# A change to a kernel

A Trainium2 kernel in raw Bass. Each change is traced through the code before it is run; then its result is given, and at the end why.

## The inputs

From the reference program:

~~~python
D_MODEL = 1024
BATCH = 1
SEQ = 256
DEPTH = 1
HEAD_DIM = 64
N_MOBA_HEADS = 8
N_FOX_HEADS = 8
MOBA_WIDTH = N_MOBA_HEADS * HEAD_DIM
FOX_WIDTH = N_FOX_HEADS * HEAD_DIM
MOBA_BLOCK = 256
MOBA_TOPK = 3
Q_CHUNK = 128
ROPE_THETA = 500000.0
ROPE_DIM = HEAD_DIM // 4
D_FF = 11 * D_MODEL // 4
CONV_WIDTH = 3
NORM_EPS = 1e-6
N_BRANCH = 2
NEG_INF = -1e30
IN_SPLITS = (MOBA_WIDTH, MOBA_WIDTH, MOBA_WIDTH, FOX_WIDTH, FOX_WIDTH, FOX_WIDTH, N_FOX_HEADS, N_BRANCH * D_MODEL)
IN_COLS = sum(IN_SPLITS)
HG_HEADS = 4
HG_DK = 128
HG_DV = 128
HG_WIDTH = HG_HEADS * HG_DV
SA_HEADS = 4
SA_DH = 64
SA_WIDTH = SA_HEADS * SA_DH
MEM_HEADS = 4
MEM_DH = 64
MEM_WIDTH = MEM_HEADS * MEM_DH
MIX_WIDTH = HG_WIDTH + SA_WIDTH + MEM_WIDTH
IDX_HEADS = 8
IDX_DH = 64
TOPK_MAX = 256
N_MEM = 256
D_FF_2 = -(-8 * D_MODEL // (3 * 256)) * 256
CHUNK = 64
Q_BLOCK = 128
EPS = 1e-6
IN_WIDTH = sum(IN_SIZES)
f32 = jnp.float32
_drawn_inputs = setup_inputs
def setup_inputs(seed=0):
    out = dict(first_inputs(seed))
    for name, value in second_inputs(seed + 1).items():
        if name != "x":
            out[name + "_2"] = value
    return out
def setup_inputs(seed=0):
    import zlib
    import numpy as np
    out = dict(_drawn_inputs(seed))
    spreads = {}
    factors = {'attn_norm_g': 3.549,
     'b_gate': 2.778,
     'moba_q_norm_g': 8.0,
     'moba_k_norm_g': 8.0,
     'fox_q_norm_g': 7.358,
     'fox_k_norm_g': 8.0,
     'ffn_norm_g': 3.018,
     'ffn_conv_b': 3.978,
     'norm_mix_2': 3.853,
     'norm_mem_2': 26.456,
     'norm_ffn_2': 13.374,
     'hg_out_gain_2': 24.698,
     'sa_q_gain_2': 193.725,
     'sa_k_gain_2': 182.107,
     'mem_q_gain_2': 27.622,
     'mem_k_gain_2': 34.664}
    for name, (base, spread) in spreads.items():
        noise = np.random.default_rng([zlib.crc32(name.encode()), seed]).standard_normal(out[name].shape)
        drawn = base * np.exp(spread * noise) if base else spread * noise
        out[name] = __import__('jax').numpy.asarray(drawn.astype(out[name].dtype))
    for name, factor in factors.items():
        out[name] = (out[name] * factor).astype(out[name].dtype)
    return out
~~~

## The kernel

This version passes the check below. Parts that the changes do not touch are left out, as marked.

~~~python
import numpy as np
from contextlib import ExitStack
import concourse.bass as bass
from concourse import mybir
from concourse.alu_op_type import AluOpType as ALU
ACT = mybir.ActivationFunctionType
AX = mybir.AxisListType
F32 = mybir.dt.float32
F32R = mybir.dt.float32r
P = 128
D = 1024
S = 256
T = S // P
# ... lines 14 to 16 left out
FT = DFF // P
CK = 2
PART = 2
PER = 4 * PART
CN = 512
RAW, SPLIT = 4, 8
FG = (0, 412, 824, 1234, 1646, 2056)
PAIRS = DFF // CN
# ... lines 25 to 36 left out
C_E8 = C_T8 + P
C_CS = C_E8 + P
C_END = C_CS + T * 16
# ... lines 40 to 274 left out
class Count:
    def __init__(self, known, sem):
        self.known, self.now, self.seen, self.sem, self.loop = known, {}, {}, sem, None
    def mark(self, ins, family, step, i=0):
# ... lines 279 to 282 left out
        if (family, step) not in self.seen:
# ... lines 284 to 286 left out
        else:
            base, per = self.seen[family, step]
            assert isinstance(i, int) and n == base + per * i, (family, step, n, base, per, i)
    def value(self, family, step, i=0):
        family = family.replace("free", "full")
        if self.known and (family, step) not in self.known:
            raise KeyError((family, step))
        base, per = self.known.get((family, step), (1, 0))
        return base + i * per if per else base
    def at(self, family, step, i=0):
        return self.sem(family), self.value(family, step, i)
    def enter(self):
        self.loop = (dict(self.now), [])
    def leave(self, times):
        was, steps = self.loop
        per = {f: n - was.get(f, 0) for f, n in self.now.items()}
        for f, s in steps:
            self.seen[f, s][1] = per[f]
        for f in self.now:
            self.now[f] = was.get(f, 0) + per[f] * times
        self.loop = None
def program(nc, dram, out, known):
# ... lines 309 to 311 left out
    def sem(name):
        if name not in sems:
            sems[name] = ctx.enter_context(nc.semaphore("s_" + name.replace(" ", "_")))
        return sems[name]
    cnt = Count(known, sem)
    done, at = cnt.mark, cnt.at
    with ctx:
        def sb(name, shape, dt=F32, where=ctx):
            return where.enter_context(nc.sbuf_tensor("b_" + name, shape, dt))
        raw = sb("raw", [P, RAW, CK, CN])
        whi = sb("whi", [P, SPLIT, CK, CN], F32R)
        wlo = sb("wlo", [P, SPLIT, CK, CN], F32R)
# ... lines 324 to 331 left out
        cst = sb("cst", [P, C_END])
        gain = sb("gain", [P, D])
        xn = sb("xn", [P, T, D])
# ... lines 335 to 342 left out
        rs = sb("rs", [P, 16 + 2 * len(NORMS)])
# ... lines 344 to 351 left out
        rp = sb("rp", [P, 4, T, 8, 8])
# ... lines 353 to 361 left out
        PT = [sb("PT", [P, 384], where=a1), rp.rearrange("p a t h d -> p (a t h d)")[:, 0:384]]
# ... lines 363 to 369 left out
        ones = rp.rearrange("p a t h d -> p (a t h d)")
        a1.close()
        a2 = ExitStack()
        ahi = sb("ahi", [P, FT, S], F32R, where=a2)
        alo = sb("alo", [P, FT, S], F32R, where=a2)
        y = sb("y", [P, 4, S], where=a2)
# ... lines 376 to 381 stand in the diff
        lflo = sb("lflo", [P, T, 512], F32R, where=a4)
        a4.close()
        logf = sb("logf", [P, T, 512], where=a3)
        vh = sb("vh", [P, T, 512], where=a3)
        hqT = sb("hqT", [P, 4, S], where=a3)
        hkT = sb("hkT", [P, 4, S], where=a3)
# ... lines 388 to 405 left out
        abs_q = xn[:, :, 512:1024]
# ... lines 407 to 413 left out
        PT2 = [xn[:, i, 512:1024] for i in range(2)]
        a3.close()
        acc = [[ctx.enter_context(nc.psum_tensor(f"acc{p}{t}", [P, 512], F32)) for t in range(T)] for p in range(2)]
        XX = ctx.enter_context(nc.psum_tensor("banks", [P, 4, 512], F32))
        X = [XX[:, n, :] for n in range(4)]
        ident = cst[:, C_ID:C_ID + P]
        NORMED = {"mkv": "mem", "qa": "x1", "ka": "x1", "wo1_0": "merged", "wo1_1": "merged", "s1": "ffn1",
# ... lines 421 to 426 stand in the diff
            c = 16 + 2 * NORMS.index(k)
            return slice(c, c + 2) if t is None else slice(c + t, c + t + 1)
        def first_head(g):
            return (20, 22, 16, 18)[g - 8] if g >= 8 else 2 * g
        def whole(g):
            return g in (8, 9)
        def pair_probs(g, i):
            if g >= 8:
                return Sm2[(g + 1) % 2][i]
            return Sm[i][:, :] if g % 2 else xn[:, i, 0:384]
# ... lines 437 to 441 left out
        def moved(name, t, i=0):
            return sem(f"acc{groups[name]['idx'] % 2}{t} free"), groups[name]["idx"] // 2 + 1 + i
        def leave(ins, name, t, i=0):
            done(ins, f"acc{groups[name]['idx'] % 2}{t} free", name, i)
        def sums(eng, name, t, i=0):
            g = groups[name]
            if t == 0:
                eng.wait_ge(sem("tile 0 summed"), g["idx"] + 1 + 2 * i)
            else:
                eng.wait_ge(sem("chunk used"), g["last"] + 1 + PER * i)
            return acc[g["idx"] % 2][t]
# ... lines 453 to 463 left out
        def _(pe):
            def claim(bank, step, i=0):
                v = cnt.value(f"bank{bank} full", step, i) - 1
                if not isinstance(v, int) or v > 0:
                    pe.wait_ge(sem(f"bank{bank} free"), v)
            def full(ins, bank, step, i=0):
                done(ins, f"bank{bank} full", step, i)
            def chunk(name, c, t, i=0):
                g = groups[name]
                hi, lo = lhs_of[g["lhs"]]
                p, turn, cols = g["idx"] % 2, g["idx"] // 2, g["n"]
                n = g["at"][c]
                nk = min(CK, g["kt"] - c * CK)
                if t == 0:
                    pe.wait_ge(sem("lo ready"), n + 1 + PER * i)
# ... lines 479 to 485 stand in the diff
                    pe.wait_ge(*(at(f"bank{OUT_BANK[2 * c]} free", f"out {2 * c}T") if c < 2 else
# ... lines 487 to 492 stand in the diff
                    first, last = n == g["first"] and k == 0, n == g["last"] and k == nk - 1
                    nc.tensor.matmul(o, a, wh, start=first, stop=False)
                    nc.tensor.matmul(o, b, wh, start=False, stop=False)
                    mm = nc.tensor.matmul(o, a, wl, start=False, stop=last)
                if t == T - 1:
                    mm.then_inc(sem("chunk used"), 1)
                elif n == g["last"]:
                    mm.then_inc(sem("tile 0 summed"), 1)
            def gemm(name, c=None, i=0):
                lastc = len(groups[name]["at"]) - 1
                for c in range(lastc + 1) if c is None else range(PART * c, min(PART * (c + 1), lastc + 1)):
                    for t in range(T):
                        chunk(name, c, t, i)
            def norm_T(k, b, tiles=range(T)):
                src = memx if k == "mem" else xn
                for t in tiles:
                    pe.wait_ge(*((sem(f"mem {t} {b} in"), 16) if k == "mem" else at("tokens scaled", f"{k} {t} {b}")))
                    claim(2 * t + b, f"{k}T")
                    for c in range(4):
                        mm = nc.tensor.transpose(X[2 * t + b][:, c * P:(c + 1) * P],
                                                 src[:, t, (4 * b + c) * P:(4 * b + c + 1) * P], ident)
                    full(mm, 2 * t + b, f"{k}T")
            def tok_T(src, step, ready, banks, blocks=4, first=0):
                pe.wait_ge(*ready)
                for b in range(0, blocks, 2):
                    bank = banks[b // 2]
                    claim(bank, step)
                    for c in range(2):
                        for t in range(T):
                            cols = slice((first + b + c) * P, (first + b + c + 1) * P)
                            mm = nc.tensor.transpose(X[bank][:, c * S + t * P:c * S + (t + 1) * P], src[:, t, cols],
                                                     ident)
                    full(mm, bank, step)
            def pair_scores(g):
# ... lines 527 to 535 left out
                rows = (slice(0, 64), slice(64, P))
                for t, c0, c1 in ((1, 0, S), (0, S, S + P)):
                    mm = [nc.tensor.matmul(X[i][:, c0:c1], qT[n][r, b, t * P:(t + 1) * P], kT[n][r, b, 0:c1 - c0],
                                           start=True, stop=not n) for i, r in enumerate(rows)]
                    if n:
                        mm = [nc.tensor.matmul(X[i][:, c0:c1], pick[r, 2 * b + i, :], c8[r, 0:c1 - c0],
# ... lines 542 to 544 left out
            def pair_T(g):
                pe.wait_ge(*at("probs ready", f"{g}"))
                for i in range(2):
                    claim(2 + i, f"probs {g}")
                    for c, to in enumerate((1, 2, 0)):
                        mm = nc.tensor.transpose(X[2 + i][:, to * P:(to + 1) * P],
                                                 pair_probs(g, i)[:, c * P:(c + 1) * P], ident)
                    full(mm, 2 + i, f"probs {g}")
            def pair_pv(g):
                for i in range(2):
                    pe.wait_ge(*at(f"bank{2 + i} free", f"probs {g}"))
                if g % 4 == 0:
                    pe.wait_ge(*moved("vb" if g else "va", 1))
# ... lines 558 to 562 left out
                for i in range(2):
                    mm = nc.tensor.matmul(o[i][:, P:S], v[i][:, 1, :], PT[i][:, S:S + P], start=False, stop=True)
                full(mm, 2, f"pv {g}")
            def mixed_scores(g):
# ... lines 567 to 572 left out
                rows, b = (slice(0, 64), slice(64, P)), g % 2
                q, k = (mqT[:, b], mkT[:, b]) if whole(g) else (sqkT[:, b], sqkT[:, 2 + b])
                for t, c0, n in pair_parts(g):
                    mm = [nc.tensor.matmul(X[i][:, c0:c0 + n], q[r, t * P:(t + 1) * P], k[r, 0:n], start=True, stop=True)
# ... lines 577 to 579 left out
            def mixed_T(g):
                pe.wait_ge(*at("mixed ready", f"{g}"))
                for i in range(2):
                    claim(2 + i, f"probs {g}")
                    for c, to in enumerate((0, 2, 1, 3) if whole(g) else (1, 2, 0)):
                        mm = nc.tensor.transpose(X[2 + i][:, to * P:(to + 1) * P],
                                                 pair_probs(g, i)[:, c * P:(c + 1) * P], ident)
                    full(mm, 2 + i, f"probs {g}")
            def mixed_pv(g):
                for i in range(2):
                    pe.wait_ge(*at(f"bank{2 + i} free", f"probs {g}"))
                for start, step in ((10, "sviq"), (8, "mkv")):
                    if g == start:
                        pe.wait_ge(*moved(step, 1))
                claim(2, f"pv {g}")
                o = [X[2][64 * i:64 * i + 64, :] for i in range(2)]
                h = 2 * (g % 2)
                v = [(mv if whole(g) else sv)[:, :, (h + i) * DH:(h + i + 1) * DH] for i in range(2)]
                c0 = 0 if whole(g) else P
                for i in range(2):
                    nc.tensor.matmul(o[i][:, 0:S], v[i][:, 0, :], PT2[i][:, 0:S], start=True, stop=False)
# ... lines 601 to 641 stand in the diff
            def act_T(i=0, short=""):
                for t in range(T):
                    pe.wait_ge(*(moved("s2", t) if short else moved("u2_0", t, i)))
                for b in range(1 if short else 2):
                    claim(b, f"a2{short}T", i)
                    for c in range(2):
                        for t in range(T):
                            mm = nc.tensor.transpose(X[b][:, c * S + t * P:c * S + (t + 1) * P],
                                                     utok[:, t, (2 * b + c) * P:(2 * b + c + 1) * P], ident)
                    full(mm, b, f"a2{short}T", i)
            def ffn2():
# ... lines 653 to 655 left out
                with pe.Fori(0, PAIRS - 1) as i:
                    cnt.enter()
# ... lines 658 to 677 left out
            def gain_column():
                pe.wait_ge(sem("mem gain row in"), 16)
                nc.tensor.transpose(acc[1][0][:, 0:KT], memg, ident[0:KT, 0:KT]).then_inc(sem("mem gain turned"), 1)
# ... lines 681 to 683 left out
            def merged_T(c, tiles=range(T)):
                for t in tiles:
# ... lines 686 to 688 left out
                    for b in range(4):
                        mm = nc.tensor.transpose(X[bank][:, b * P:(b + 1) * P],
# ... lines 691 to 727 left out
            def index(p):
                rows = (slice(0, 64), slice(64, P))
# ... lines 730 to 733 left out
                for t, c0, n in ((1, 0, S), (0, S, P)):
                    mm = [nc.tensor.matmul(X[i][:, c0:c0 + n], iqT[r, p, t * P:(t + 1) * P], ikT[r, 0:n],
# ... lines 736 to 738 left out
            def turn(name):
                src, banks, _ = TURN2[name]
                if name == "iq":
                    pe.wait_ge(*moved("iqb", 1))
                ready = {"hk": ("hgrn k", "0"), "hq": ("hgrn q", "0")}.get(name, ("heads ready", name))
                tok_T(src, f"{name}T", moved("sviq", 1) if name == "iq" else at(*ready), banks, 2 * len(banks))
                if name == "iq":
                    claim(2, "ikT")
                    for t in range(T):
                        mm = nc.tensor.transpose(X[2][:, t * P:(t + 1) * P], ikk[:, t, :], ident)
                    full(mm, 2, "ikT")
            def hgrn_decay(u):
                h, t = u // 2, u % 2
                pe.wait_ge(*at("log f split", "0"))
# ... lines 753 to 776 left out
            def hgrn_out(h):
                pe.wait_ge(*moved("hi", 1))
# ... lines 779 to 811 left out
        def _(sp):
# ... lines 813 to 884 left out
            for c in range(2):
                for t in range(T):
                    sp.wait_ge(*moved(f"d2_{c}", t))
# ... lines 888 to 891 left out
        def _(act):
            A = nc.scalar.activation
            act.dma_start(ident, dram["consts"][:, C_ID:C_ID + P]).then_inc(sem("identity in"), 16)
            act.dma_start(memg, dram["norm_mem_2"][0, :].rearrange("(k p) -> k p", p=P)).then_inc(sem("mem gain row in"), 16)
            nc.scalar.preload_act_table_set("natural_log_exp_and_others")
            def row(dst, name, family):
                act.dma_start(dst, dram[name][0, :].partition_broadcast(P)).then_inc(sem(family), 16)
            nxt = [0]
            def hi_one(n, i=0):
                c = chunks[n]
                if n > 0:
                    act.wait_ge(sem(f"raw {n % RAW} in"), 16 * (n // RAW + 1) + 16 * (PER // RAW) * i)
                if n in groups["s1"]["at"] + groups["s2"]["at"]:
                    act.wait_ge(sem(f"first rows {n % RAW} in"), 16 if n <= groups["s1"]["last"] else 32)
                if n >= SPLIT:
                    act.wait_ge(sem("chunk used"), n - SPLIT + 1 + PER * i)
                if c["w"] == "w_mem_kv_2":
                    for k in range(c["nk"]):
                        if n == 0:
                            act.wait_ge(sem("first rows in" if k == 0 else "raw 0 in"), 16)
                        ins = A(whi[:, n % SPLIT, k, 0:c["n"]], raw[:, n % RAW, k, 0:c["n"]], ACT.Copy,
                                scale=gcol[:, c["row"] // P + k:c["row"] // P + k + 1])
                else:
                    ins = A(whi[:, n % SPLIT, 0:c["nk"], 0:c["n"]], raw[:, n % RAW, 0:c["nk"], 0:c["n"]], ACT.Copy)
                ins.then_inc(sem("hi ready"), 1)
            def hi_to(n):
                while nxt[0] <= min(n, len(chunks) - 1):
                    hi_one(nxt[0])
                    nxt[0] += 1
# ... lines 921 to 937 left out
            def scaled(dst, a, func, k, t):
                return A(dst, a, func, scale=rs[:, rstd(k, t)])
# ... lines 940 to 955 left out
            def next_gain(k, name):
                act.wait_ge(*at("tokens scaled", f"{k} 1 1"))
                row(gain[:, :], name, "gain in")
            def heads_in(name, src, sqs, k, n=512, tiles=range(T)):
                last = {"qa": "mk", "ka": "qa", "qb": "ka", "kb": "qb", "mq": None, "sqk": "mq"}.get(name)
                if last and 0 in tiles:
                    act.wait_ge(*at("head squares", last))
# ... lines 963 to 968 left out
            def turned(dst, step, banks):
                columns = {"qb": (0, 0), "kb": (1, 1), "sqk": (2, 3), "mq": (4,)}.get(step)
                for n, b in enumerate(banks):
                    act.wait_ge(*at(f"bank{b} full", f"{step}T"))
                    block = X[b].rearrange("p (c t) -> p c t", t=S)
                    if columns:
                        act.wait_ge(*at("bank0 free", "vecT"))
# ... lines 976 to 996 left out
            def mixed_exps(g):
                act.wait_ge(*at("max ready", f"{g}"))
                if g == 8:
                    act.wait_ge(*at("tokens scaled", "x2 1 1"))
                elif g == 9:
                    act.wait_ge(*at("bank1 full", "index 3"))
                for i in range(2):
                    pr, j = pair_probs(g, i), first_head(g) + i
                    for t, c0, n in pair_parts(g):
                        src = X[i][:, c0:c0 + n] if whole(g) else pr[:, c0:c0 + n]
# ... lines 1007 to 1012 left out
            def mixed_scaled(g):
                act.wait_ge(*at("sum inverted", f"{g}"))
                for i in range(2):
                    pr, j = pair_probs(g, i), first_head(g) + i
                    for t, c0, n in pair_parts(g):
                        ins = A(pr[:, c0:c0 + n], pr[:, c0:c0 + n], ACT.Copy, scale=rc[:, j, t:t + 1])
# ... lines 1019 to 1023 left out
                    act.wait_ge(*at(f"bank{2 + i} full", f"probs {g}"))
                    done(A(PT2[i][:, 0:n], X[2 + i][:, 0:n], ACT.Copy), f"bank{2 + i} free", f"probs {g}")
            def mixed_pv_out(g):
                act.wait_ge(*at("bank2 full", f"pv {g}"))
                act.wait_ge(*at("index summed", "7"))
                done(A(ohi[:, pair_block(g), :], X[2][:, 0:S], ACT.Copy), "out hi", f"{g}")
# ... lines 1030 to 1090 stand in the diff
                first = groups["g2_0"]["first"]
                def gate_in(i=0, short=""):
                    name, n = ("s2", REST) if short else ("g2_0", CN)
                    if not short:
                        v = cnt.value("gate weighted", "2", i) - 1
                        act.wait_ge(sem("gate weighted"), v if known else 1)
                    for t in range(T):
                        a = sums(act, name, t, i)
                        scaled(gtok[:, t, 0:n], a[:, 0:n], ACT.Copy, "ffn2", t)
                        ins = scaled(ltok[:, t, 0:n], a[:, 0:n], ACT.Abs, "ffn2", t)
                        if short:
                            done(ins, "short gate in", f"{t}")
                        else:
                            leave(ins, name, t, i)
                def gate_log(i=0, short=""):
                    n = REST if short else CN
                    act.wait_ge(*(at("short gate in", "1") if short else moved("g2_0", 1, i)))
                    done(A(ltok[:, :, 0:n], ltok[:, :, 0:n], ACT.Exp, scale=-1.0), "gate exp", f"2{short}", i)
                    act.wait_ge(*at("gate exp", f"2{short}", i))
                    done(A(ltok[:, :, 0:n], ltok[:, :, 0:n], ACT.Ln, bias=1.0), "gate ln", f"2{short}", i)
                def sigmoid(i=0, short=""):
                    n = REST if short else CN
                    act.wait_ge(*at("gate log", f"2{short}", i))
                    done(A(etok[:, :, 0:n], etok[:, :, 0:n], ACT.Exp), "gate sigmoid", f"2{short}", i)
                def act_hi(i=0, short=""):
                    for b in range(1 if short else 2):
                        act.wait_ge(*at(f"bank{b} full", f"a2{short}T", i))
                        dst = ahi[:, FT - 2:FT, :] if short else ahi[:, bass.ds(4 * i + 2 * b, 2), :]
                        done(A(dst, X[b].rearrange("p (c t) -> p c t", t=S), ACT.Copy), "act hi", f"2{short} {b}", i)
# ... lines 1120 to 1142 left out
            def log_one_plus(name, buf):
                act.wait_ge(*moved(name, 1))
# ... lines 1145 to 1156 left out
            for kind, n, *rest in ORDER1["act"]:
# ... lines 1158 to 1167 left out
                elif kind == "decay sums":
                    act.wait_ge(*at("bank3 full", "decay sums"))
                    act.wait_ge(sem("decay rows cleared"), 1)
# ... lines 1171 to 1185 left out
                elif kind == "vectors":
                    act.wait_ge(*at("bank0 full", "vecT"))
# ... lines 1188 to 1192 left out
                elif kind == "gate log":
# ... lines 1194 to 1199 left out
                    cols = gates[:, :, gate_cols(g)]
                    part = sq[:, :, 0:cols.shape[2]]
                    act.wait_ge(*moved(n, 0))
# ... lines 1203 to 1208 left out
                elif kind == "mix":
                    cols = gates[:, :, gate_cols(n)]
# ... lines 1211 to 1335 left out
        def _(dve):
            V = nc.vector
            nxt = [0]
            def lo_one(n, i=0):
                c = chunks[n]
                dve.wait_ge(sem("hi ready"), n + 1 + PER * i)
                if c["w"] == "w_mem_kv_2":
                    for k in range(c["nk"]):
                        ins = V.scalar_tensor_tensor(wlo[:, n % SPLIT, k, 0:c["n"]], raw[:, n % RAW, k, 0:c["n"]],
                                                     gcol[:, c["row"] // P + k:c["row"] // P + k + 1],
                                                     whi[:, n % SPLIT, k, 0:c["n"]].bitcast(F32), ALU.mult, ALU.subtract)
                else:
                    ins = V.tensor_tensor(wlo[:, n % SPLIT, 0:c["nk"], 0:c["n"]], raw[:, n % RAW, 0:c["nk"], 0:c["n"]],
                                          whi[:, n % SPLIT, 0:c["nk"], 0:c["n"]].bitcast(F32), ALU.subtract)
                ins.then_inc(sem("lo ready"), 1)
            def lo_to(n):
                while nxt[0] <= min(n, len(chunks) - 1):
                    lo_one(nxt[0])
                    nxt[0] += 1
# ... lines 1355 to 1382 left out
            def residual(name, t):
                c = int(name[-1])
                a = sums(dve, name, t)
                cols = x[:, t, c * CN:(c + 1) * CN]
                leave(V.tensor_tensor(cols, a[:, :], cols, ALU.add), name, t)
            def norm_step(kind, k, *rest):
# ... lines 1389 to 1393 left out
                elif kind == "norm gain":
                    c, t = rest
                    ready = (sem("last gain in"), 16) if k == "ffn2" else gain_at({"ffn1": 2, "x2": 3}[k])
# ... lines 1397 to 1401 left out
            def head_squares(step, sqs, heads, width=DH, name=None):
                dve.wait_ge(*moved(name or step, 1))
# ... lines 1404 to 1409 left out
            def head_norm(step, src, heads, gains, width=DH, rope=False):
# ... lines 1411 to 1418 left out
                dve.wait_ge(*at("heads scaled", step))
                if step == "mk":
                    dve.wait_ge(sem("small in"), 16 * 4)
                for n, (h0, h1, g) in enumerate(gains):
                    part = view[:, :, h0:h1, :]
                    b = g.unsqueeze(1).unsqueeze(1).to_broadcast([P, T, h1 - h0, width])
                    ins = V.tensor_tensor(part, part, b, ALU.mult)
# ... lines 1426 to 1455 left out
            def mixed_max(g):
# ... lines 1457 to 1459 left out
                for i in range(2):
                    dve.wait_ge(*at(f"bank{i} full", f"scores {g}"))
                    pr, j = pair_probs(g, i), first_head(g) + i
                    if whole(g):
                        done(V.tensor_reduce(mx[:, j, :], X[i].rearrange("p (t n) -> p t n", t=T), AX.X, ALU.max),
                             "row max", f"{g} {i}")
                        continue
                    for t, c0, n in pair_parts(g):
                        ins = V.tensor_tensor_reduce(out=pr[:, c0:c0 + n], in0=X[i][:, c0:c0 + n],
                                                     in1=madd[:, c0:c0 + n], scale=1.0, scalar=FLOOR,
# ... lines 1470 to 1473 left out
                done(V.tensor_scalar(nm[:, two, :], mx[:, two, :], -DH ** -0.5, None, ALU.mult), "max ready", f"{g}")
            def mixed_divide(g):
                two = slice(first_head(g), first_head(g) + 2)
                for i in range(2):
                    dve.wait_ge(*(at(f"bank{i} free", f"scores {g}") if whole(g) else at("exps ready", f"{g}")))
                done(V.reciprocal(rc[:, two, :], sm[:, two, :]), "sum inverted", f"{g}")
            def mixed_low(g):
                dve.wait_ge(*at("out hi", f"{g}"))
# ... lines 1482 to 1490 stand in the diff
                        blk = FT - 2 if short else 4 * i + 2 * b
                        for lag in (1, 2):
                            for c in range(2):
                                step = f"{m}{short} {b} {c}"
# ... lines 1495 to 1537 stand in the diff
                first = groups["g2_0"]["first"]
                def gate_log(i=0, short=""):
                    n = REST if short else CN
                    dve.wait_ge(*at("gate ln", f"2{short}", i))
                    done(V.scalar_tensor_tensor(etok[:, :, 0:n], gtok[:, :, 0:n], 0.0, ltok[:, :, 0:n], ALU.min,
                                                ALU.subtract), "gate log", f"2{short}", i)
                def weigh(i=0, short=""):
                    n = REST if short else CN
                    dve.wait_ge(*at("gate sigmoid", f"2{short}", i))
                    done(V.tensor_tensor(etok[:, :, 0:n], gtok[:, :, 0:n], etok[:, :, 0:n], ALU.mult), "gate weighted",
                         f"2{short}", i)
                def product(i=0, short=""):
                    name, cols = ("s2", SHORT["u2"]) if short else ("u2_0", slice(0, CN))
                    n = cols.stop - cols.start
                    dve.wait_ge(*at("gate weighted", f"2{short}", i))
                    if not short:
                        for b in range(2):
                            v = cnt.value(f"bank{b} full", "a2T", i) - 1
                            dve.wait_ge(sem(f"bank{b} full"), v if known else 1)
                    for t in range(T):
                        a = sums(dve, name, t, i)
                        leave(V.scalar_tensor_tensor(utok[:, t, 0:n], a[:, cols], rs[:, rstd("ffn2", t)],
                                                     etok[:, t, 0:n], ALU.mult, ALU.mult), name, t, i)
                def act_lo(i=0, short=""):
                    for b in range(1 if short else 2):
                        dve.wait_ge(*at("act hi", f"2{short} {b}", i))
                        blks = slice(FT - 2, FT) if short else bass.ds(4 * i + 2 * b, 2)
                        done(V.tensor_tensor(alo[:, blks, :], X[b].rearrange("p (c t) -> p c t", t=S),
                                             ahi[:, blks, :].bitcast(F32), ALU.subtract), f"bank{b} free",
                             f"a2{short}T", i)
# ... lines 1568 to 1596 left out
            def merge(c, t):
                dve.wait_ge(*mixed((3 + c) * CN))
# ... lines 1599 to 1601 left out
            def merged(c, t):
                dve.wait_ge(*moved(f"brb{c}", t))
                dve.wait_ge(*moved(f"bra{c}", t))
                cols = xn[:, t, c * CN:(c + 1) * CN]
# ... lines 1606 to 1611 left out
            for kind, n, *rest in ORDER1["dve"]:
# ... lines 1613 to 1625 left out
                elif kind == "decay sums":
                    dve.wait_ge(*at("decay hi", "0"))
                    for row in (32, 96):
                        ins = V.scalar_tensor_tensor(c8[row:row + 8, :], X[3][0:8, 0:S], -1.0,
# ... lines 1630 to 1637 left out
                elif kind == "sums" and n == "fg0":
                    dve.wait_ge(sem("gate bias in"), 16)
                    bias = gates[:, 0, gate_cols(0)]
                    for t in reversed(range(T)):
                        a = sums(dve, n, t)
                        cols = gates[:, t, gate_cols(0)]
# ... lines 1644 to 1646 left out
                    dve.wait_ge(*moved("fg0", 0))
# ... lines 1648 to 1667 left out
                elif kind == "sums" and n[:3] == "bra":
                    c = int(n[3:])
                    dve.wait_ge(*mixed((c + 1) * CN))
# ... lines 1671 to 1692 left out
            def index(p):
                for i in range(2):
                    h = 2 * p + i
                    dve.wait_ge(*at(f"bank{i} free", f"index {p}"))
                    for t, c in halves:
                        if h == 0:
                            ins = V.tensor_scalar(sco[:, c], rel[0][:, c], iw[:, t, h:h + 1], None, ALU.mult)
                        else:
                            if t == 1:
                                dve.wait_ge(*at("index summed", f"{h - 1}"))
                            ins = V.scalar_tensor_tensor(sco[:, c], rel[i][:, c], iw[:, t, h:h + 1], sco[:, c],
# ... lines 1704 to 1723 left out
            def decayed(u):
# ... lines 1725 to 1736 left out
                if t == 0:
                    ins = V.tensor_tensor(kx[:, :], dec[:, 0, :], k, ALU.mult)
                else:
                    ins = V.tensor_tensor(qx[:, :], dec[:, 7, :], q, ALU.mult)
# ... lines 1741 to 1823 left out
        def _(pool):
            G = nc.gpsimd
            G.memset(ones, 1.0).then_inc(sem("ones set"), 1)
            def rope(name):
# ... lines 1828 to 1835 left out
                for n, (a, b) in enumerate(((x1, cos), (x2, sin), (x2, cos), (x1, sin))):
                    ins = G.tensor_tensor(rp[:, n], a, b, ALU.mult)
# ... lines 1838 to 1856 left out
def build(nc, known):
    dram = {n: nc.dram_tensor(f"in_{n}", s, F32, kind="ExternalInput").ap() for n, s in SHAPES.items()}
# ... lines 1859 to 1865 left out
    known = build(core(), {})
# ... lines 1867 to 1872 left out
~~~

## The check

Each version is built for the chip and then run in the instruction-level simulator with its race detector on. The run must end, and the outputs must be finite and agree with the reference within bounds. A version can fail by a data race, a semaphore race, a deadlock, NaN or inf, wrong values, a read of memory that it has not written, or a refusal by the build. The simulator fills memory that was never written with NaN and refuses most reads of bytes that still belong to an earlier tile.

## Change 1, to the kernel above

~~~diff
--- before.py
+++ after.py
@@ -376,6 +376,9 @@
         e = sb("e", [P, 4, S], where=a2)
         lg = sb("lg", [P, 4, S], where=a2)
         gtok, utok = xn[:, :, 0:CN], xn[:, :, CN:2 * CN]
+        gT = xn[:, 0, :].rearrange("p (c t) -> p c t", t=S)
+        scales = rp.rearrange("p a t h d -> p (a t h d)")[:, 0:S]
+        diagonal = rp.rearrange("p a t h d -> p (a t h d)")[:, S:2 * S].rearrange("p (t n) -> p t n", t=T)
         etok, ltok = [b.rearrange("p c t -> p (c t)").rearrange("p (t n) -> p t n", t=T) for b in (e, lg)]
         a2.close()
         a3, a4 = ExitStack(), ExitStack()
@@ -421,6 +424,7 @@
                   "hf": "x2", "hq": "x2", "s2": "ffn2"}
         SHORT = {"u1": slice(0, REST), "g1": slice(REST, 2 * REST), "g2": slice(0, REST), "u2": slice(REST, 2 * REST)}
         SUMMED = {"ffn1": "wo1_", "x2": "d1_", "ffn2": "wo2_"}
+        FEATURE_MAJOR = ("s1", "g1", "u1")
         SIDE = {"mem": (ohi, olo), "x1": (hhi, hlo), "ffn1": (ohi, olo), "x2": (hhi, hlo), "ffn2": (hhi, hlo)}
         lhs_of = {"h": (hhi, hlo), "o": (ohi, olo), "act": (ahi, alo)}
         def rstd(k, t=None):
@@ -479,7 +483,8 @@
                 if n == g["first"] and turn > 0:
                     pe.wait_ge(sem(f"acc{p}{t} free"), turn + i)
                 if name in NORMED:
-                    pe.wait_ge(*at(f"bank{2 * t + c // PART} free", f"{NORMED[name]}T"))
+                    for tile in range(T) if name[:2] in FEATURE_MAJOR else (t,):
+                        pe.wait_ge(*at(f"bank{2 * tile + c // PART} free", f"{NORMED[name]}T"))
                 if t == 0 and name[:2] == "br":
                     pe.wait_ge(*at("bank2 free", f"pv {g['k0'] + 2 * c + 1}"))
                 if t == 0 and name[:2] == "wo" and g["lhs"] == "o":
@@ -487,6 +492,16 @@
                                  at("bank2 free", ("pv 11", "pv 9")[c - 2])))
                 for k in range(nk):
                     kk = g["k0"] + c * CK + k
+                    if name[:2] in FEATURE_MAJOR:
+                        for j in range(2):
+                            cols = slice((2 * t + j) * P, (2 * t + j + 1) * P)
+                            wh, wl = whi[:, n % SPLIT, k, cols], wlo[:, n % SPLIT, k, cols]
+                            o = acc[p][t][:, j * S:(j + 1) * S]
+                            first, last = n == g["first"] and k == j == 0, n == g["last"] and k == nk - 1 and j == 1
+                            nc.tensor.matmul(o, wh, hi[:, kk, :], start=first, stop=False)
+                            nc.tensor.matmul(o, wh, lo[:, kk, :], start=False, stop=False)
+                            mm = nc.tensor.matmul(o, wl, hi[:, kk, :], start=False, stop=last)
+                        continue
                     a, b = hi[:, kk, t * P:(t + 1) * P], lo[:, kk, t * P:(t + 1) * P]
                     wh, wl = whi[:, n % SPLIT, k, 0:cols], wlo[:, n % SPLIT, k, 0:cols]
                     o = acc[p][t][:, 0:cols]
@@ -601,41 +616,27 @@
                 for i in range(2):
                     mm = nc.tensor.matmul(o[i][:, c0:S], v[i][:, 1, :], PT2[i][:, S:S + S - c0], start=False, stop=True)
                 full(mm, 2, f"pv {g}")
-            def ffn_T(m, which, i=0, short=""):
-                src, base = (gtok, 0) if which == "g" else (utok, 2)
+            def scale_rows():
+                pe.wait_ge(*at("scale diagonal", "ffn1"))
+                claim(0, "scale rows")
                 for t in range(T):
-                    pe.wait_ge(*(moved(f"s{m}", t) if short else moved(f"{which}{m}_0", t, i)))
-                for b in range(1 if short else 2):
-                    step = f"{which}{m}{short}T"
-                    claim(base + b, step, i)
-                    for c in range(2):
-                        for t in range(T):
-                            mm = nc.tensor.transpose(X[base + b][:, c * S + t * P:c * S + (t + 1) * P],
-                                                     src[:, t, (2 * b + c) * P:(2 * b + c + 1) * P], ident)
-                    full(mm, base + b, step, i)
+                    mm = nc.tensor.matmul(X[0][:, t * P:(t + 1) * P], cst[:, C_E8:C_E8 + P], diagonal[:, t, :],
+                                          start=True, stop=True)
+                full(mm, 0, "scale rows")
             def ffn1():
                 gemm("g1_0", 0)
-                ffn_T(1, "g", short="s")
+                scale_rows()
                 gemm("g1_0", 1)
-                ffn_T(1, "u", short="s")
-                def pair(i, last):
-                    gemm("u1_0", 0, i)
-                    ffn_T(1, "g", i)
-                    gemm("u1_0", 1, i)
-                    if not last:
-                        gemm("g1_0", 0, i + 1)
-                    else:
-                        pe.wait_ge(*at("act split", "1", 0))
-                        gemm("d1_0", 0)
-                    ffn_T(1, "u", i)
-                    if not last:
-                        gemm("g1_0", 1, i + 1)
                 with pe.Fori(0, PAIRS - 1) as i:
                     cnt.enter()
-                    pair(i, False)
+                    gemm("u1_0", 0, i)
+                    gemm("u1_0", 1, i)
+                    gemm("g1_0", 0, i + 1)
+                    gemm("g1_0", 1, i + 1)
                 cnt.leave(PAIRS - 1)
-                pair(PAIRS - 1, True)
-                for c in range(1, -(-FT // (CK * PART))):
+                gemm("u1_0", 0, PAIRS - 1)
+                gemm("u1_0", 1, PAIRS - 1)
+                for c in range(-(-FT // (CK * PART))):
                     if c < PAIRS:
                         pe.wait_ge(*at("act split", "1", c))
                     gemm("d1_0", c)
@@ -1030,61 +1031,59 @@
             def ffn1():
                 m = 1
                 first = groups[f"g{m}_0"]["first"]
-                def move(which, i=0, short=""):
-                    name, cols = (f"s{m}", SHORT[f"{which}{m}"]) if short else (f"{which}{m}_0", slice(0, CN))
-                    n = cols.stop - cols.start
-                    dst, base = (gtok, 0) if which == "g" else (utok, 2)
-                    for t in range(T):
-                        a = sums(act, name, t, i)
-                        if not short and t == 0:
-                            for b in range(base, base + 2):
-                                v = cnt.value(f"bank{b} full", f"{which}{m}T", i) - 1
-                                act.wait_ge(sem(f"bank{b} full"), v if known else 1)
-                        ins = scaled(dst[:, t, 0:n], a[:, cols], ACT.Copy, f"ffn{m}", t)
-                        if not short or which == "u":
-                            leave(ins, name, t, i)
                 def gate_in(i=0, short=""):
                     v = cnt.value("act split", f"{m}{short}", i) - 1
                     if not isinstance(v, int) or v > 0:
                         act.wait_ge(sem("act split"), v)
                     for b in range(1 if short else 2):
-                        act.wait_ge(*at(f"bank{b} full", f"g{m}{short}T", i))
+                        act.wait_ge(*(moved(f"s{m}", 1) if short else moved(f"g{m}_0", b, i)))
                         blk = FT - 2 if short else 4 * i + 2 * b
                         for c in range(2):
-                            ins = A(y[:, 2 * b + c, :], X[b][:, c * S:(c + 1) * S], ACT.Identity,
+                            ins = A(y[:, 2 * b + c, :], gT[:, 2 * b + c, :], ACT.Identity,
                                     bias=vT[:, bass.ds(blk + c + 3 * FT, 1)],
                                     scale=vT[:, bass.ds(blk + c + 2 * FT, 1)])
                         done(ins, "gate in", f"{m}{short} {b}", i)
-                def finish(i=0, short=""):
+                def gate_log(i=0, short=""):
                     n = 2 if short else 4
-                    act.wait_ge(*at(f"bank{0 if short else 1} free", f"g{m}{short}T", i))
+                    act.wait_ge(*at("gate convolved", f"{m}{short}", i))
                     done(A(lg[:, 0:n, :], y[:, 0:n, :], ACT.Abs), "gate abs", f"{m}{short}", i)
                     act.wait_ge(*at("gate abs", f"{m}{short}", i))
                     done(A(lg[:, 0:n, :], lg[:, 0:n, :], ACT.Exp, scale=-1.0), "gate exp", f"{m}{short}", i)
                     act.wait_ge(*at("gate exp", f"{m}{short}", i))
                     done(A(lg[:, 0:n, :], lg[:, 0:n, :], ACT.Ln, bias=1.0), "gate ln", f"{m}{short}", i)
+                def sigmoid(i=0, short=""):
+                    n = 2 if short else 4
                     act.wait_ge(*at("gate log", f"{m}{short}", i))
                     done(A(e[:, 0:n, :], e[:, 0:n, :], ACT.Exp), "gate sigmoid", f"{m}{short}", i)
+                def act_hi(i=0, short=""):
+                    n = 2 if short else 4
                     act.wait_ge(*at("act ready", f"{m}{short}", i))
                     dst = ahi[:, FT - 2:FT, :] if short else ahi[:, bass.ds(4 * i, 4), :]
                     done(A(dst, y[:, 0:n, :], ACT.Copy), "act hi", f"{m}{short}", i)
                 hi_to(first + PART - 1)
-                move("g", short="s")
-                move("u", short="s")
+                act.wait_ge(*at("bank0 full", "scale rows"))
+                done(A(scales, X[0][:, 0:S], ACT.Copy), "bank0 free", "scale rows")
+                gate_in(short="s")
+                hi_to(first + 2 * PART - 1)
+                gate_log(short="s")
                 hi_to(first + 3 * PART - 1)
-                gate_in(short="s")
+                sigmoid(short="s")
+                act_hi(short="s")
                 hi_to(first + 4 * PART - 1)
-                finish(short="s")
                 with act.Fori(0, PAIRS) as i:
                     cnt.enter()
-                    move("g", i)
-                    for n in range(PER, PER + 2 * PART):
-                        hi_one(first + n, i)
+                    hi_one(first + PER, i)
                     gate_in(i)
-                    for n in range(PER + 2 * PART, 2 * PER):
-                        hi_one(first + n, i)
-                    move("u", i)
-                    finish(i)
+                    hi_one(first + PER + 1, i)
+                    hi_one(first + PER + 2, i)
+                    hi_one(first + PER + 3, i)
+                    gate_log(i)
+                    hi_one(first + PER + 4, i)
+                    hi_one(first + PER + 5, i)
+                    sigmoid(i)
+                    hi_one(first + PER + 6, i)
+                    hi_one(first + PER + 7, i)
+                    act_hi(i)
                 cnt.leave(PAIRS)
                 nxt[0] = first + PER + PER * PAIRS
             def ffn2():
@@ -1482,9 +1481,28 @@
                 blk = pair_block(g)
                 done(V.tensor_tensor(olo[:, blk, :], X[2][:, 0:S], ohi[:, blk, :].bitcast(F32), ALU.subtract),
                      "bank2 free", f"pv {g}")
+            def scale_diagonal():
+                for t in range(T):
+                    ins = V.tensor_scalar(diagonal[:, t, :], ident, rs[:, rstd("ffn1", t)], 0.125, ALU.mult, ALU.mult)
+                done(ins, "scale diagonal", "ffn1")
             def ffn1():
+                scale_diagonal()
                 m = 1
                 first = groups[f"g{m}_0"]["first"]
+                def row_scale(n):
+                    return scales.unsqueeze(1).to_broadcast([P, n, S])
+                def scale(i=0, short=""):
+                    v = cnt.value("gate convolved", f"{m}{short}", i) - 1
+                    if not isinstance(v, int) or v > 0:
+                        dve.wait_ge(sem("gate convolved"), v)
+                    if short:
+                        dve.wait_ge(*at("bank0 free", "scale rows"))
+                    for b in range(1 if short else 2):
+                        name, t = (f"s{m}", 1) if short else (f"g{m}_0", b)
+                        a = sums(dve, name, t, i)
+                        ins = V.tensor_tensor(gT[:, 2 * b:2 * b + 2, :], a.rearrange("p (c t) -> p c t", t=S),
+                                              row_scale(2), ALU.mult)
+                        leave(ins, name, t, i)
                 def conv(i=0, short=""):
                     for b in range(1 if short else 2):
                         dve.wait_ge(*at("gate in", f"{m}{short} {b}", i))
@@ -1495,43 +1513,63 @@
                                 if lag == 2:
                                     dve.wait_ge(*at("tap added", step, i))
                                 ins = V.scalar_tensor_tensor(
-                                    y[:, 2 * b + c, lag:S], X[b][:, c * S:(c + 1) * S - lag],
+                                    y[:, 2 * b + c, lag:S], gT[:, 2 * b + c, 0:S - lag],
                                     vT[:, bass.ds(blk + c + (2 - lag) * FT, 1)], y[:, 2 * b + c, lag:S],
                                     ALU.mult, ALU.add)
                                 if lag == 1:
                                     done(ins, "tap added", step, i)
-                        done(ins, f"bank{b} free", f"g{m}{short}T", i)
-                def finish(i=0, short=""):
+                    done(ins, "gate convolved", f"{m}{short}", i)
+                def gate_log(i=0, short=""):
                     n = 2 if short else 4
                     step = f"{m}{short}"
                     dve.wait_ge(*at("gate ln", step, i))
                     done(V.scalar_tensor_tensor(e[:, 0:n, :], y[:, 0:n, :], 0.0, lg[:, 0:n, :], ALU.min,
                                                 ALU.subtract), "gate log", step, i)
+                def product(i=0, short=""):
+                    n = 2 if short else 4
+                    step = f"{m}{short}"
                     dve.wait_ge(*at("gate log", step, i))
                     for b in range(n // 2):
-                        dve.wait_ge(*at(f"bank{2 + b} full", f"u{m}{short}T", i))
-                        done(V.tensor_tensor(y[:, 2 * b:2 * b + 2, :], y[:, 2 * b:2 * b + 2, :],
-                                             X[2 + b].rearrange("p (c t) -> p c t", t=S), ALU.mult),
-                             f"bank{2 + b} free", f"u{m}{short}T", i)
-                    dve.wait_ge(*at(f"bank{1 + n // 2} free", f"u{m}{short}T", i))
+                        name, t = (f"s{m}", 0) if short else (f"u{m}_0", b)
+                        a = sums(dve, name, t, i)
+                        leave(V.tensor_tensor(y[:, 2 * b:2 * b + 2, :], y[:, 2 * b:2 * b + 2, :],
+                                              a.rearrange("p (c t) -> p c t", t=S), ALU.mult), name, t, i)
                     dve.wait_ge(*at("gate sigmoid", step, i))
+                    done(V.tensor_tensor(e[:, 0:n, :], e[:, 0:n, :], row_scale(n), ALU.mult), "gate weighted", step, i)
+                    dve.wait_ge(*at("gate weighted", step, i))
+                    dve.wait_ge(*moved(name, t, i))
                     done(V.tensor_tensor(y[:, 0:n, :], y[:, 0:n, :], e[:, 0:n, :], ALU.mult), "act ready", step, i)
+                def act_lo(i=0, short=""):
+                    n = 2 if short else 4
+                    step = f"{m}{short}"
                     dve.wait_ge(*at("act hi", step, i))
                     blks = slice(FT - 2, FT) if short else bass.ds(4 * i, 4)
                     done(V.tensor_tensor(alo[:, blks, :], y[:, 0:n, :], ahi[:, blks, :].bitcast(F32), ALU.subtract),
                          "act split", step, i)
+                lo_to(first + PART - 1)
+                scale(short="s")
+                lo_to(first + 2 * PART - 1)
+                conv(short="s")
+                gate_log(short="s")
+                product(short="s")
                 lo_to(first + 3 * PART - 1)
-                conv(short="s")
+                act_lo(short="s")
                 lo_to(first + 4 * PART - 1)
-                finish(short="s")
                 with dve.Fori(0, PAIRS) as i:
                     cnt.enter()
-                    for n in range(PER, PER + 2 * PART):
-                        lo_one(first + n, i)
+                    scale(i)
+                    lo_one(first + PER, i)
+                    lo_one(first + PER + 1, i)
                     conv(i)
-                    for n in range(PER + 2 * PART, 2 * PER):
-                        lo_one(first + n, i)
-                    finish(i)
+                    lo_one(first + PER + 2, i)
+                    lo_one(first + PER + 3, i)
+                    gate_log(i)
+                    lo_one(first + PER + 4, i)
+                    lo_one(first + PER + 5, i)
+                    product(i)
+                    lo_one(first + PER + 6, i)
+                    lo_one(first + PER + 7, i)
+                    act_lo(i)
                 cnt.leave(PAIRS)
                 nxt[0] = first + PER + PER * PAIRS
             def ffn2():
~~~

### Trace

1. Hunks in order.
 - Views `gT` (xn tile 0, four blocks of 256), `scales` (rp columns 0:256) and `diagonal` (rp columns 256:512).
 - The tuple `FEATURE_MAJOR`.
 - `chunk` waits for both tiles' norm banks and swaps operands for s1, g1 and u1, writing `acc[p][t]` in two halves.
 - PE `ffn_T` goes; `scale_rows` (bank 0) comes, with a flat loop order.
 - ACT loses `move`, reads gT, and is split into `gate_log`, `sigmoid` and `act_hi`.
 - DVE gains `scale_diagonal`, `scale`, "gate convolved", and "gate weighted" for block 1. `product` reads acc.

2. Shapes of the swapped matmul. The stationary operand is `whi[:, n % SPLIT, k, cols]`, 128x128. The moving operand is `hi[:, kk, :]`, 128x256. The output is `acc[p][t][:, j * S:(j + 1) * S]`, 128x256 fp32, so two halves fill one 2 KiB bank. Both operands remain F32R. The product is W.T times h, features by tokens. Tile t=0 has features 0:256 and t=1 has 256:512. For s1, `SHORT` places u1 at 0:REST and g1 at REST:2*REST. DFF is 2816, so REST = 2816 - 5*512 = 256, and u is in acc tile 0 and g in tile 1. `scale` takes `(f"s{m}", 1)` and `product` takes `(f"s{m}", 0)`. They match.

3. Does sharing a bank between two halves lose a sum? `first` holds only for k == j == 0 in the first chunk. The Trainium skill's PSUM page says the starting matmul clears bits over the whole bank, and that a later matmul without the flag overwrites where bits are clear. Half 1's first write comes after that clear and overwrites; its second adds. At k=1, j=0 no clear occurs. The last stop is at j=1. Both sums survive.

4. Token coverage. A t=0 chunk now reads all 256 tokens of hi and lo, so it needs tile 1's split. The new wait loops `tile in range(T)` over `bank{2 * tile + c // PART} free`. For c=0 that is banks 0 and 2; for c=2, banks 1 and 3. g1 and u1 come after s1 on the same PE. Closed.

5. Scale rows. `diagonal[:, t, :]` is ident times rs times 0.125. The matmul with `C_E8` gives sum over p of E8[p, m] * diag[p, n]; if E8 is all 8.0, this is rs[n] on every partition. The fill lines of E8 are left out; its name and the factor 0.125 agree, and 8*0.125 is exact. `claim(0, "scale rows")` waits for the previous user of bank 0, ACT copies it out and increments bank0 free, and `scale(short="s")` waits for that before reading `scales`.

6. Who owns rp? Earlier users are Pool rope and `PT[1]` (columns 0:384), both finished before the wo1 sums that ffn1's norm depends on. The second block has no rope, and nothing there writes rp. `ones` was already overwritten by rope and PT before this change. No live data is lost.

7. Is xn tile 0 free for gT? The short scale waits `chunk used` at the last s1 chunk, which PE issues after the ffn1 transposes, and the skill states matmuls complete in program order. A later rewrite at x2 follows d1. Free.

8. Is rs for ffn1 visible to DVE in `scale_diagonal`? The block has no wait of its own. The lines that write rs and DVE's order up to ffn1 are left out. DVE reaches ffn1 after the norm gain step, the splits of ffn1T and weight splits that wait `hi ready` from ACT; whether ACT's rs instruction precedes one of these is not printed. This stays an open risk without a printed fault.

9. Prologue run by hand, f = first. PE runs s1 (f-4..f-1), g1 chunks f and f+1, then scale rows. ACT does hi to f+1, then waits bank0 full. DVE does the diagonal and lo to f+1, then waits bank0 free. PE needs only lo f+1 and the diagonal, so this moves. ACT gate_in waits for acc tile 1 of s1, which scale leaves. ACT hi to f+3, DVE lo to f+3, then conv; ACT gate_log follows "gate convolved". ACT hi f+5 needs chunk used f-2, held by s1, and raw slots whose lo is f+1, done. The sigmoid waits for gate log, product for the sigmoid, act_hi for product. Hi f+7 needs chunk used f, which g1 supplies, and lo f+3, done. No cycle.

10. Loop trip 0. DVE scale waits g chunks f..f+3, whose lo is done. ACT hi f+8 needs chunk used f+1 and lo f+4. gate_in, then hi f+9..f+11 need at most chunk used f+4. DVE lo f+8, f+9, conv, lo f+10, f+11. ACT gate_log, then hi f+12, f+13 need chunk used f+5, f+6: u chunks, which need lo f+4..f+7 (done) and acc released by the short product and scale. DVE gate log, lo f+12, f+13, product. The sigmoid precedes hi f+14, f+15, which need chunk used f+8, all of u. Then act_hi, act_lo. Trip 2 is the same plus 16. Trip 4 splits d1 chunks 0..7; its hi needs only u_4 finished. PE's d1 part c waits `act split` c for c up to 4, and part 5 uses the short blocks split earlier. It ends cleanly.

11. Accumulator release counts. Each tile of s1, g1 and u1 gets exactly one `leave`: gate tiles in scale, u tiles in product, s1 tile 1 in scale and tile 0 in product. `turn + i` sees one increment per trip and parity. The acc wait covers DVE's PSUM read, so PE does not enter a bank still being read.

12. Removed waits. gT is rewritten at trip i after "gate convolved" reaches base-1+i, or 1+i; the convs themselves waited `gate in`, so ACT's read is covered. y is rewritten by ACT after act split. conv reads gT after gate in, which waits both moves. e goes sigmoid, weighted, then the last multiply, each with a wait; `moved(name, t, i)` covers the y products, the earlier half being in order on DVE. lg is rewritten after convolved, behind DVE's previous read.

13. Shared counter. "gate weighted" is also used by ffn2, whose target comes from `cnt.value`, so the base shifts with the six ffn1 increments (one short, five loop). The bank counts likewise come from the first build; PE's loop now marks nothing, and `leave` handles a zero difference.

14. Operand legality and values. `a.rearrange` on a PSUM tensor follows `rp.rearrange` on an SBUF tensor. DVE takes one PSUM tensor at most in scale and product. Gate is scaled before the convolution; u is scaled through e times row_scale, giving y*u*sigmoid*rs. The algebra agrees.

15. Weighing. No printed line yields a cycle, overwritten data or a wrong index. The riskiest new access is DVE's read of rs in `scale_diagonal`, whose ordering rests on left-out lines; a data race there would be the first failure. For gT and scales, the closing lines are `sums` and the bank0 free wait. The forecast is a pass.

Verdict before the run: it passes the check (chance of passing: 75 in 100).

### Result

The version passed the check.

## Why change 1 passed

A near version failed with a data race:

~~~text
RaceCondition: Single-core race (core 0)
WRITE(b_olo) without proper synchronization with prior op READ(b_olo) which is PE instruction #1003, but this WRITE is only synchronized with PE instructions through #998.
Prior Instruction I-1321 :  PE Matmult out=[dt.float32@acc00_set+256:[[512, 128], [1, 256]]] in=[dt.float32r@b_olo_set:[[2048, 128], [1, 256]], dt.float32r@b_whi_set+128:[[8192, 128], [1, 128]]] start_tensor_calc=False stop_tensor_calc=False tile_size=(128, 128) tile_position=(0, 0) 
[cut]
~~~

From that version to this one:

~~~diff
--- before.py
+++ after.py
@@ -484,5 +484,6 @@
                     pe.wait_ge(sem(f"acc{p}{t} free"), turn + i)
                 if name in NORMED:
-                    pe.wait_ge(*at(f"bank{2 * t + c // PART} free", f"{NORMED[name]}T"))
+                    for tile in range(T) if name[:2] in FEATURE_MAJOR else (t,):
+                        pe.wait_ge(*at(f"bank{2 * tile + c // PART} free", f"{NORMED[name]}T"))
                 if t == 0 and name[:2] == "br":
                     pe.wait_ge(*at("bank2 free", f"pv {g['k0'] + 2 * c + 1}"))
@@ -1060,7 +1061,7 @@
                     dst = ahi[:, FT - 2:FT, :] if short else ahi[:, bass.ds(4 * i, 4), :]
                     done(A(dst, y[:, 0:n, :], ACT.Copy), "act hi", f"{m}{short}", i)
+                hi_to(first + PART - 1)
                 act.wait_ge(*at("bank0 full", "scale rows"))
                 done(A(scales, X[0][:, 0:S], ACT.Copy), "bank0 free", "scale rows")
-                hi_to(first + PART - 1)
                 gate_in(short="s")
                 hi_to(first + 2 * PART - 1)
~~~

The swapped matmul in `chunk` takes `lo[:, kk, :]`, all 256 tokens, as its moving operand, while the old one took only tile t's 128 columns. The t=0 chunk therefore also reads what the side split writes for tile 1.

The loop `for tile in range(T) if name[:2] in FEATURE_MAJOR else (t,)` waits for banks 0 and 2 at c < 2 and for banks 1 and 3 after that, so both tiles are split before the first read.

The near version waited on `2 * t + c // PART` alone. Its message shows that gap. The reader is PE #1003, with output `acc00_set+256` (t=0, j=1), `b_olo` `[1, 256]` (every token) and `b_whi_set+128` (second column block). In the code's order this is the fifth matmul of an s1 chunk with k=0.

The write to `b_olo` was ordered only after PE #998, five earlier. If matmuls alone are counted, that is the last instruction before this chunk. The writer is likely the DVE split of tile 1; the message does not name it. The deciding rule is the checker's, from the message: a write needs an order with a prior read of the same bytes. The missing wait is in the code. On a chip the t=0 sums could have used an unsplit tile 1; not run.

The trace in hindsight. The forecast was right. Step 4 decided it, naming the wait over both tiles with banks 0 and 2, then 1 and 3. Step 9 also placed ACT's `hi` work before the bank 0 wait, the order that keeps the prologue moving.

One claim in step 9 is false: "Hi f+7 needs chunk used f, which g1 supplies". A count of f is reached when chunk f-1 ends, which is the last chunk of s1. The absence of a cycle stands.

Step 8 left the order of the `rs` read open, and step 5 guessed the fill of `C_E8` from its name. Step 6 rested on unprinted ordering. The simulator pass settles these for the checker only.

To carry over. When a matmul's operands are swapped so that one tile's chunk reads every token, check that its wait covers the writers of all the tiles, not only the tile that indexes the accumulator.
